# A change to a kernel

A Trainium2 kernel in raw Bass. Each change is traced through the code before it is run; then its result is given, and at the end why.

## The inputs

From the reference program:

~~~python
D_MODEL = 1024
BATCH = 1
SEQ = 128
DEPTH = 2
DEC_BATCH = 1
DEC_SEQ = 512
PAST_LEN = 128
GRID_W = 64
HEAD_DIM = 64
NA_HEADS = 8
NA_WIDTH = NA_HEADS * HEAD_DIM
FNET_GROUPS = 4
FNET_GROUP_DIM = 128
FNET_WIDTH = FNET_GROUPS * FNET_GROUP_DIM
WIN_ROWS = 8
WIN_COLS = 16
D_FF = 2816
N_SUB = 3
N_MOD = 3 * N_SUB
IN_WIDTH = 3 * NA_WIDTH + FNET_WIDTH + 2 * D_MODEL
Q_BLOCK = 128
ATTN_SCALE = HEAD_DIM ** -0.5
ALPHA = (2 * DEPTH) ** 0.25
BETA = (8 * DEPTH) ** -0.25
LN_EPS = 1e-5
NEG_INF = -1e30
kernel_name = 'hybrid_fnet_natten_macaron_deepnorm_step'
_drawn_inputs = setup_inputs
def setup_inputs(seed: int = 0) -> dict:
    key = jax.random.key(seed)
    ks = jax.random.split(key, 20)
    nrm = lambda k_, shape, s: jax.random.normal(k_, shape, jnp.float32) * s
    return {
        'x_prompt': nrm(ks[0], (BATCH, SEQ, D_MODEL), 1.0),
        'x_sample': nrm(ks[1], (DEC_BATCH, DEC_SEQ, D_MODEL), 1.0),
        'cache_k': nrm(ks[2], (DEC_BATCH, DEPTH, NA_HEADS, PAST_LEN, HEAD_DIM), 1.0),
        'cache_v': nrm(ks[3], (DEC_BATCH, DEPTH, NA_HEADS, PAST_LEN, HEAD_DIM), 1.0),
        'c': nrm(ks[4], (DEC_BATCH, D_MODEL), 1.0),
        'c_ctx': nrm(ks[5], (D_MODEL,), 1.0),
        'w_ada': nrm(ks[6], (DEPTH, D_MODEL, N_MOD * D_MODEL), 0.5 * D_MODEL ** -0.5),
        'b_ada': nrm(ks[7], (DEPTH, N_MOD * D_MODEL), 0.01),
        'ln_g': 1.0 + nrm(ks[8], (DEPTH, N_SUB, D_MODEL), 0.01),
        'ln_b': nrm(ks[9], (DEPTH, N_SUB, D_MODEL), 0.01),
        'w_ff1_up': nrm(ks[10], (DEPTH, D_MODEL, 2 * D_FF), D_MODEL ** -0.5),
        'w_ff1_down': nrm(ks[11], (DEPTH, D_FF, D_MODEL), BETA * D_FF ** -0.5),
        'w_in': nrm(ks[12], (DEPTH, D_MODEL, IN_WIDTH), D_MODEL ** -0.5),
        'rpb': nrm(ks[13], (DEPTH, NA_HEADS, 2 * WIN_ROWS - 1, 2 * WIN_COLS - 1), 0.02),
        'w_fourier': nrm(ks[14], (DEPTH, FNET_WIDTH, D_MODEL), BETA * FNET_WIDTH ** -0.5),
        'w_na_out': nrm(ks[15], (DEPTH, NA_WIDTH, D_MODEL), BETA * NA_WIDTH ** -0.5),
        'w_out': nrm(ks[16], (DEPTH, D_MODEL, D_MODEL), BETA * D_MODEL ** -0.5),
        'w_ff2_up': nrm(ks[17], (DEPTH, D_MODEL, 2 * D_FF), D_MODEL ** -0.5),
        'w_ff2_down': nrm(ks[18], (DEPTH, D_FF, D_MODEL), BETA * D_FF ** -0.5),
    }
def setup_inputs(seed=0):
    import zlib
    import numpy as np
    out = dict(_drawn_inputs(seed))
    spreads = {}
    factors = {'cache_k': 8.0, 'cache_v': 8.0, 'b_ada': 4.264, 'rpb': 8.0, 'w_na_out': 3.68}
    for name, (base, spread) in spreads.items():
        noise = np.random.default_rng([zlib.crc32(name.encode()), seed]).standard_normal(out[name].shape)
        drawn = base * np.exp(spread * noise) if base else spread * noise
        out[name] = __import__('jax').numpy.asarray(drawn.astype(out[name].dtype))
    for name, factor in factors.items():
        out[name] = (out[name] * factor).astype(out[name].dtype)
    return out
~~~

## The kernel

This version passes the check below. Parts that the changes do not touch are left out, as marked.

~~~python
import numpy as np
from contextlib import ExitStack
import concourse.bass as bass
import concourse.mybir as mybir
F32 = mybir.dt.float32
F32R = mybir.dt.float32r
BF16 = mybir.dt.bfloat16
ALU = mybir.AluOpType
ACT = mybir.ActivationFunctionType
AX_X = mybir.AxisListType.X
P = 128
D = 1024
KD = D // P
DEPTH = 2
LAT, CTX = 512, 128
T = LAT + CTX
# ... lines 17 to 38 left out
LAST_CUT = 384
LAST_SEGS = (((0, LAST_CUT, 0),), ((LAST_CUT, LAT, 0), (LAT, T, 1)))
# ... lines 41 to 56 left out
    def __init__(self, sem, per_layer, first=0):
        self.sem, self.per_layer, self.first = sem, per_layer, first
# ... lines 59 to 61 left out
    def next(self, k=1):
        self.n += k
        return self.at()
# ... lines 65 to 78 left out
def build(nc, a):
    ctx = ExitStack()
    with ctx:
        def sb(name, shape, dt=F32):
            return ctx.enter_context(nc.sbuf_tensor(name, shape, dt))
        def sem(name):
            return ctx.enter_context(nc.semaphore(name))
# ... lines 86 to 93 left out
        ada_w = sb("ada_w", [P, 2, D])
        junk = sb("junk", [P, D], BF16)
        csilu = sb("csilu", [P, 2, D])
        cst_h = sb("cst_h", [P, 4, P], F32R)
        cst_l = sb("cst_l", [P, 4, P], F32R)
        ident = sb("ident", [P, P])
        ones = sb("ones", [P, P])
        lng = sb("lng", [P, DEPTH * 3 * KD])
        lnb = sb("lnb", [P, DEPTH * 3 * KD])
        lng0 = sb("lng0", [P, DEPTH * 3 * KD])
        lnb0 = sb("lnb0", [P, DEPTH * 3 * KD])
        bada = sb("bada", [P, (1 + DEPTH * 3) * ADA_SUB])
        mods = [sb(f"mods{s}", [P, 2, ADA_SUB]) for s in range(3)]
        acc4 = sb("acc4", [P, 2, 2])
        lnm = sb("lnm", [P, 2, 2, KD])
        epsc = sb("epsc", [P, 1])
        zone_bytes = 92288
        z0 = -(-nc.sbuf_base // 32) * 32
        sb("zone", [P, zone_bytes // 4 + 8])
        def at(name, off, shape, dt=F32):
            size = 4 * int(np.prod(shape[1:]))
            assert off + size <= zone_bytes, (name, off + size)
            return nc.alloc_sbuf_tensor_at(name, shape, dt, offset=z0 + off)
        Hh = at("Hh", 51200, [P, 8, T], F32R)
        Hl = at("Hl", 71680, [P, 8, T], F32R)
        sg = at("sg", 0, [P, 2, HT])
        hf = at("hf", 2560, [P, 2, HT])
        std = at("std", 33280, [P, 2, HT])
        u32 = at("u32", 35840, [P, 8, HT])
        u32_first = at("u32_first", 0, [P, 4, HT])
        def u32_of(h, k):
            return u32[:, 2 * (k % 4) + k // 4 if h else k % 4, :]
        def u32_opening(h, k):
            return u32_of(1, k) if h else u32_first[:, k % 4, :]
        sq = at("sq", 40960, [P, 4, HT])
        total = at("total", 46080, [P, 2, HT])
        sqtotal = at("sqtotal", 48640, [P, 2, HT])
        last_std = at("last_std", 33280, [P, T])
# ... lines 132 to 137 stand in the diff
            return T - LAST_CUT if h else LAST_CUT
        def spare(name, hi, lo):
            return at(name + "_hi", hi, [P, 16, P], F32R), at(name + "_lo", lo, [P, 16, P], F32R)
        spare_f = spare("spare_f", 5120, 13312)
        snaps = at("snaps", 5120, [P, 4, HT])
        Th = at("Th", 10240, [P, 4, 4, HT], F32R)
        Tl = at("Tl", 30720, [P, 4, 4, HT], F32R)
        def token_split(x, k):
            return x[:, (0, 1, 3, 2)[k], :, :]
        def two_rows(blocks):
            return blocks.rearrange("p (a b) n -> p a (b n)", a=2)
        def operand(w, j, s):
            b = (16 * s + 4 * j) % 32
            return w[:, :, :, :].rearrange("p s b n -> p (s b) n")[:, b:b + 4, :]
        def part(r, q):
            return two_rows(w_raw[:, r, 4 * q:4 * q + 4, :])
        def part_sum(j):
            return sums_at[j // 2][:, 2 * (j % 2):2 * (j % 2) + 2, HT:HT + 256]
        def operand_source(r, j):
            kind, q = OPERANDS[j]
            return part(r, q) if kind == "part" else part_sum(q)
        spare_h = spare("spare_h", 61440, 81920)
        spare_v = spare("spare_v", 59392, 77952)
        query_hi = at("query_hi", 51200, [P, 16, P], F32R)
        query_lo = (at("query_lo0", 86144, [P, 12, P], F32R), at("query_lo1", 31232, [P, 4, P], F32R))
        def query_low(j):
            return query_lo[0][:, j, :] if j < 12 else query_lo[1][:, j - 12, :]
        spare_g = (at("spare_g_hi", 21504, [P, 16, P], F32R), None)
        u_rows = nc.alloc_sbuf_tensor_at("u_rows", [P, 2 * KD, T], F32R, offset=u0)
        def kept_block(w, j):
            hi, lo = w
            if lo is None:
                c = HT + (j % 2) * P
# ... lines 171 to 179 left out
        first_w = [at(f"first_w{i}", off, [P, D])[:, :] for i, off in enumerate(
# ... lines 181 to 210 left out
        psum = ctx.enter_context(nc.psum_tensor("psum", [P, 8, 512], F32))
        def bank(u, b, lo, hi, p0=0, p1=P):
            return psum[p0:p1, 2 * (u % 4) + b, lo:hi]
        def first_mods(i):
            return psum[:, 6 + i % 2, 4 * i:4 * i + 4]
        def mod_sums(i, g, j=None):
            c = 2 * P * (i % 2)
            return psum[HD * g:HD * g + 2, 2 + i // 2, c:c + 2 * P] if j is None else \
                psum[HD * g:HD * g + 2, 2 + i // 2, c + P * j:c + P * j + P]
        def first_mods_ready(h, k):
            return MODS_READY[k][h]
        def scores(i, w):
            return psum[:, i % 2, 0:w]
        def turned(i, lo, hi):
            return psum[:, 2 + i % 2, lo:hi]
        def head_out(n, e):
            return psum[HD * e:HD * e + HD, 4 + n % 2, 0:P]
        def heads_out(n):
            return psum[:, 4 + n % 2, 0:P]
        def piece_out(f, w):
            return psum[:, 6 + f % 2, 0:w]
# ... lines 232 to 246 left out
        s_gath = sem("bias_gathered")
        s_wload = [sem(f"w_loaded{s}") for s in range(2)]
        s_whi = sem("w_hi_done")
        s_wsplit = sem("w_split")
        s_wstart = sem("w_tile_started")
        s_aload = [sem(f"ada_loaded{s}") for s in range(2)]
        s_adone = sem("ada_chunk_done")
        s_ada0 = [sem(f"first_ada_loaded{k}") for k in range(KD)]
        s_craw = [sem(f"c_loaded{v}") for v in range(2)]
        s_bada = sem("bada_loaded")
        s_csilu = sem("csilu_done")
        s_ccol = sem("c_columns_loaded")
        s_scol = sem("c_columns_silu")
        s_eye = sem("identity_loaded")
        s_frow = sem("first_mod_rows_summed")
        s_fcopy = sem("first_mod_rows_copied")
        s_fsum = sem("first_mods_summed")
        s_first = sem("first_mods")
        s_fu = sem("first_u_rounded")
        s_scaled = sem("x_scaled")
        s_init = sem("constants_ready")
        s_full = sem("psum_full")
        s_free = sem("psum_free")
        s_func = sem("function_done")
        s_h = sem("hidden_ready")
        s_dve = sem("vector_step")
        s_mods = sem("mods_ready")
        s_u32 = sem("modulated")
        s_u = sem("u_ready")
        s_mean = sem("mean_ready")
        s_xc = sem("centred")
        s_sq = sem("squared")
        s_sum = sem("sum_ready")
# ... lines 280 to 285 stand in the diff
        s_std = sem("deviation_ready")
        s_xn = sem("normed")
        s_y = sem("post_norm_done")
        s_att = sem("attention_inputs")
        s_max = sem("max_ready")
        s_sc = sem("scores_ready")
        s_exp = sem("exp_done")
        s_o = sem("head_output_ready")
        s_scl = sem("probs_scaled")
        s_fhi = sem("fourier_piece_rounded")
        s_of = sem("head_output_stored")
        s_fill = sem("fourier_piece_ready")
        s_fev = sem("fourier_piece_stored")
        s_pt = sem("probs_transposed")
        s_ptc = sem("probs_copied")
        s_mix = sem("branch_inputs_split")
        s_mrg = sem("merged_split")
        s_kv = sem("kv_stored")
        s_out = sem("y_stored")
        s_wsum = sem("weight_sum_ready")
        s_ophi = sem("operand_hi_done")
        s_opsplit = sem("operand_split")
        s_prod = sem("product_done")
        s_snap = sem("product_copied")
        s_late = sem("late_gate_summed")
        s_add = sem("value_summed")
        s_hsum = sem("hidden_product_ready")
        s_hhi = sem("hidden_hi_done")
        s_tsum = sem("token_sum_step")
        s_thi = sem("token_sum_hi_done")
        s_tlow = sem("token_sum_split")
        def pe_met():
            nc.tensor.sem_inc(s_stands["pe"], 1)
        def act_met():
            nc.scalar.sem_inc(s_stands["act"], 1)
        def dve_met():
            nc.vector.sem_inc(s_stands["dve"], 1)
        s_stands = {e: sem("wait_taken_" + e) for e in ("pe", "act", "dve")}
        block = ctx.enter_context(nc.Block())
        def make(which, **other):
            per = dict(PER_LAYER)
            sems = dict(
                tile=s_wstart, use=s_free, full=s_full, func=s_func, h=s_h, mods=s_mods, u32=s_u32,
                sum=s_sum, added=s_added, sqsum=s_sqsum, var=s_var, std=s_std, u=s_u, mean=s_mean, xc=s_xc, sq=s_sq, xn=s_xn, y=s_y, att=s_att, max=s_max, scl=s_scl,
# ... lines 330 to 336 left out
        def _(sp):
# ... lines 338 to 383 left out
            for k in range(KD):
                blocks_done(0, k)
                sp.dma_start(a["yT"][k][:, 0:LAST_CUT], X[:, k, 0:LAST_CUT]).then_inc(s_out, 16)
            for first, n in ((0, 2), (2, 2), (6, 2), (4, 1), (5, 1)):
# ... lines 388 to 391 left out
                sp.dma_start(a["yT"][first:first + n].rearrange("k p t -> p k t")[:, :, LAST_CUT:T],
                             X[:, first:first + n, LAST_CUT:T]).then_inc(s_out, 16)
            sp.wait_ge(s_out, 16 * (KD + 5))
        @block.tensor
        def _(pe):
            C = make("tile use full h u mean sum sqsum var att sc max scl pt ptc o of fill fev mix mrg opsplit prod snap tlow".split(), u=0)
# ... lines 398 to 428 left out
            def next_use():
                pe.wait_ge(s_free, use.at(3))
# ... lines 431 to 433 left out
            def all_evacuated():
                pe.wait_ge(s_free, use.at())
# ... lines 436 to 453 left out
            def mean_of(u):
                pe.wait_ge(s_sum, C["sum"].next())
                pe.matmul(bank(u, 0, 0, HT), ones[:, :], total[:, half_no[0], :], start=True,
                          stop=True).then_inc(s_mean, 1)
                C["mean"].next()
            def variance_of(u):
                pe.wait_ge(s_sqsum, C["sqsum"].next())
                pe.matmul(bank(u, 1, 0, HT), ones[:, :], sqtotal[:, half_no[0], :], start=True,
                          stop=True).then_inc(s_var, 1)
                C["var"].next()
                half_no[0] ^= 1
            half_no = [0]
            def down_halves(nk, mh, ml, ready, spares):
                kept = []
                for h in range(2):
                    for pair in range(KD // 2):
                        u = next_use()
                        if (h, pair) == (1, 0):
                            un = next_use()
                        for b in range(2):
# ... lines 474 to 476 left out
                                    ready(h, k)
                                t, j = divmod(n * nk + k, 16)
                                if t == len(kept):
                                    kept.append(take(spares[t - 2] if t >= 2 else None))
                                wh, wl = kept_block(kept[t], j)
                                rh, rl = half(mh, ml, h)(k)
                                out = bank(u, b, 0, HT)
                                m1 = pe.matmul(out, wh, rh, start=(k == 0), stop=False)
                                if j == 0 and (t > 0) == (h == 1):
                                    started(m1)
                                pe.matmul(out, wh, rl, start=False, stop=False)
                                mm = pe.matmul(out, wl, rh, start=False, stop=(k == nk - 1))
                            if h == 1 and n == 0:
                                mean_of(un)
                            if h == 1 and n == 3:
                                variance_of(un)
                        filled(mm)
            def last_mean(u, h):
                pe.wait_ge(s_sum, C["sum"].next())
                mm = pe.matmul(bank(u, 0, 0, last_width(h)), ones[:, :], last_total[:, last_cols(h)], start=True,
                               stop=(h == 0))
                if h == 1:
                    pe.wait_ge(s_lastx, 2)
                    mm = pe.matmul(bank(u, 0, 0, last_width(h)), ones[:, :], X[:, KD - 1, last_cols(h)], start=False,
                                   stop=True)
                mm.then_inc(s_mean, 1)
                C["mean"].next()
            def last_variance(u, h):
                out = bank(u, 1, 0, last_width(h))
                if h == 0:
                    pe.wait_ge(s_sqsum, C["sqsum"].next())
                    mm = pe.matmul(out, ones[:, :], last_sqtotal[:, last_cols(h)], start=True, stop=True)
# ... lines 509 to 515 stand in the diff
            def last_down(nk, mh, ml, ready, spares):
                kept = []
                for h in range(2):
                    for pair in range(KD // 2):
                        u = next_use()
                        if (h, pair) == (1, 0):
                            un = next_use()
                        for b in range(2):
                            n = 2 * pair + b
                            for k in range(nk):
                                if n == 0:
                                    ready(h, k)
                                t, j = divmod(n * nk + k, 16)
                                if t == len(kept):
                                    kept.append(take(spares[t - 2] if t >= 2 else None))
                                wh, wl = kept_block(kept[t], j)
                                rh, rl = mh[:, k, last_cols(h)], ml[:, k, last_cols(h)]
                                out = bank(u, b, 0, last_width(h))
                                m1 = pe.matmul(out, wh, rh, start=(k == 0), stop=False)
                                if j == 0 and (t > 0) == (h == 1):
                                    started(m1)
                                pe.matmul(out, wh, rl, start=False, stop=False)
                                mm = pe.matmul(out, wl, rh, start=False, stop=(k == nk - 1))
                            if h == 1 and n == 0:
                                last_mean(un, 0)
                            if h == 1 and n == 3:
                                last_variance(un, 0)
                            if (h, n) == (1, KD - 2):
                                mm.then_inc(s_full, 1)
                        filled(mm)
# ... lines 546 to 551 stand in the diff
                    mm = stationary(tiles, [bank(u, h, 0, HT) for h in range(2)],
                                    [half(mh, ml, h) for h in range(2)], nk, ready if n == n0 else None)
                    filled(mm)
            def pairs(trips, tiles_per, uses_per, body, extra=()):
                assert tiles_per % 2 == 0 and uses_per % 4 == 0
                start = use_no[0]
                over(pe, trips, [(tile, tiles_per), (use, uses_per), (C["full"], uses_per)]
                     + list(extra), body, pe_met)
                use_no[0] = start + uses_per * trips
            def u_ready(h, k):
                pe.wait_ge(s_u, C["u"].at() + (h * KD + k + 1))
            def both(tiles, h, per_k):
                us = [next_use() for _ in tiles]
                for k in range(KD):
                    u_ready(h, k)
                    for u, t in zip(us, tiles):
                        for b in range(2):
                            wh, wl = [w[:, b * KD + k, :] for w in t]
                            rh, rl = half(Uh, Ul, h)(k)
                            out = bank(u, b, 0, HT)
                            m1 = pe.matmul(out, wh, rh, start=(k == 0), stop=False)
                            if per_k is not None:
                                per_k(m1)
                                per_k = None
                            pe.matmul(out, wh, rl, start=False, stop=False)
                            mm = pe.matmul(out, wl, rh, start=False, stop=(k == KD - 1))
                        if k == KD - 1:
                            filled(mm)
            def one(t, h, begun=0, between=None):
                u = next_use()
                for b in range(2):
                    for k in range(KD):
                        wh, wl = [w[:, b * KD + k, :] for w in t]
# ... lines 585 to 592 left out
            def first_up():
                tiles = [take(), take()]
                both(tiles, 0, started)
                un = next_use()
                mean_of(un)
                late = [take(spare_f)]
                one(late[0], 0)
                variance_of(un)
# ... lines 601 to 606 left out
            def opening():
# ... lines 608 to 618 left out
                def turn_rows(i):
# ... lines 620 to 622 left out
                    for j in range(2):
                        for g in range(2):
                            mm = pe.matmul(first_mods(i)[:, 2 * j:2 * j + 2], mod_row[:, i, j * P:(j + 1) * P],
                                           ident[:, HD * g:HD * g + 2], start=(g == 0), stop=(g == 1))
# ... lines 627 to 744 left out
            def attention(hh):
                def pair_evacuated(p):
                    back = next(b for b in range(4) if (use_no[0] - 1 - b) % 4 == p)
                    pe.wait_ge(s_free, use.at(back))
                piece = fourier_pieces()
                f0 = C["fill"].n
                for n in range(STEPS + 2):
                    if n < STEPS:
                        if n == 0:
                            pe.wait_ge(s_free, use.at(T // P))
# ... lines 755 to 761 left out
                        if j < QB:
# ... lines 763 to 766 left out
                            for e in range(2):
                                po = HD * e
                                pe.matmul(psum[:, e, 256:384], query(hh, po, hp, j),
# ... lines 770 to 792 left out
                    if 1 <= n <= STEPS:
                        if n == 1:
                            pair_evacuated(1)
                        for b in units(n - 1):
                            pe.wait_ge(s_scl, C["scl"].next())
                            for t in range(width(b) // P):
                                mm = pe.transpose(turned(b, t * P, (t + 1) * P), pr[:, b % 4, t * P:(t + 1) * P],
                                                  ident[:, :])
# ... lines 801 to 860 left out
            def fourier_pieces():
# ... lines 862 to 893 left out
                def context_channels(f):
                    ch, cl = [c[:, 2:4, :] for c in (cst_h, cst_l)]
                    for g in range(2):
                        fh, fl = [x[:, 4, g * P:(g + 1) * P] for x in (Fh, Fl)]
                        mm = products(psum[:, 6 + f % 2, 256 * g:256 * g + 256], (fh, fl), (ch, cl), True, True)
                    return mm
                def context_tokens(f, stored):
                    pe.wait_ge(s_fev, stored + f)
                    products(psum[:, 6 + f % 2, 256:258], (cst_h[:, 0, :], cst_l[:, 0, :]),
# ... lines 903 to 918 left out
            def mixing(first):
# ... lines 920 to 924 left out
                un = next_use()
                mean_of(un)
# ... lines 927 to 931 left out
                later_query(0, lambda: pe.wait_ge(s_wsplit, query_tile), between=lambda: variance_of(un))
# ... lines 933 to 992 left out
            pe.sem_inc(s_wstart, 1)
# ... lines 994 to 1000 left out
        def _(act):
            C = make("use full func mods u32 u xc sq added var std xn y att max exp pt ptc o of fill fhi mrg ada kv wraw whi wsum prod snap late add hsum tsum".split())
# ... lines 1003 to 1043 left out
            def seven_products(at, prepare):
# ... lines 1045 to 1068 left out
                act.wait_ge(s_free, use.at())
# ... lines 1070 to 1096 left out
                round_tile()
                round_token_sums(3)
                first_operands()
                ada_pair()
            def down_tiles(pairs):
                for i in range(2):
                    round_tile()
                    ada_pair()
                    ada_pair()
                    if i == 0:
                        round_tile()
                    else:
                        first_operands()
                    for _ in range(2, pairs[i]):
                        ada_pair()
            def load_ada(chunk, s):
                act.dma_start(ada_w[:, s, :], a["ada"][chunk]).then_inc(s_aload[s], 16)
            def ada_pair():
                for s in (1, 0):
                    c = C["ada"].at()
                    if not isinstance(c, int):
                        c = act.snap(c)
                    act.wait_ge(s_adone, c)
                    load_ada(c + FIRST_ADA, s)
                    C["ada"].next()
            def last_squares(h):
                for k in range(KD):
                    act.wait_ge(s_xc, C["xc"].next())
                    if h == 0 and k >= 4:
                        act.wait_ge(s_added, C["added"].next())
                    slot = k % 4 if h == 0 else k
                    act.activation(last_sq[h][:, slot, :], X[:, k, last_cols(h)], ACT.Square).then_inc(s_sq, 1)
                    C["sq"].next()
# ... lines 1130 to 1136 stand in the diff
            def last_finish(l, s, h):
                for k in range(KD - 2 * h):
                    act.wait_ge(s_xn, C["xn"].next())
                    C["u32"].next()
                    col = l * (3 * KD) + (s * KD + k)
                    x = X[:, k, last_cols(h)]
                    act.activation(x, x, ACT.Identity, bias=lnb[:, col:col + 1], scale=lng[:, col:col + 1])                        .then_inc(s_y, 1)
                    C["y"].next()
                if h == 1:
                    for c in ("xn", "u32", "y"):
                        C[c].next(2)
                    C["u"].next(2 * KD)
            def last_sublayer(l, s, spares, late):
                round_tile()
                act.wait_ge(s_free, use.at())
                for i, spare in enumerate(spares):
                    round_tile(1 + i, spare)
                for _ in range(late):
                    ada_pair()
                skip(KD // 2 + 1)
                last_squares(0)
                last_deviation(use_no[0], 0)
                act.wait_ge(s_mods, C["mods"].next())
                last_finish(l, s, 0)
                skip(KD // 2 - 1)
                last_squares(1)
                last_deviation(use_no[0], 1)
                last_finish(l, s, 1)
            def squares(h):
                for k in range(KD):
                    act.wait_ge(s_xc, C["xc"].next())
                    if k >= 4:
                        act.wait_ge(s_added, C["added"].next())
# ... lines 1170 to 1172 left out
            def deviation(u, h):
                act.wait_ge(s_var, C["var"].next())
                act.activation(std[:, h, :], bank(u, 1, 0, HT), ACT.Sqrt, bias=epsc[:, 0:1]).then_inc(s_std, 1)
# ... lines 1176 to 1178 left out
            def finish(l, s, h, between=None):
                for k in range(KD):
                    act.wait_ge(s_xn, C["xn"].next())
                    C["u32"].next()
                    if (l, s) != (DEPTH - 1, 2):
                        act.wait_ge(s_u, C["u"].at() + (KD if h else k - 3))
                        for lo, hi, v in SEGS[h]:
                            i = act.activation(u32_of(h, k)[:, lo - h * HT:hi - h * HT], X[:, k, lo:hi], ACT.Identity,
                                               bias=lnm[:, v, 1, k:k + 1], scale=lnm[:, v, 0, k:k + 1])
# ... lines 1188 to 1190 left out
                    act.activation(X[:, k, h * HT:(h + 1) * HT], X[:, k, h * HT:(h + 1) * HT], ACT.Identity,
                                   bias=lnb[:, col:col + 1], scale=lng[:, col:col + 1]).then_inc(s_y, 1)
# ... lines 1193 to 1197 left out
            def last_products(l, s, spares, more, late):
                round_tile()
                act.wait_ge(s_free, use.at())
# ... lines 1201 to 1217 left out
            def gate_half():
                u = use_no[0]
                act.wait_ge(s_full, C["full"].next())
                act.wait_ge(s_free, use.at(1))
# ... lines 1222 to 1241 left out
            def opening():
                def first_input(h, k):
# ... lines 1244 to 1249 left out
                    for lo, hi, v in SEGS[h]:
                        q = act.activation(u32_opening(h, k)[:, lo - h * HT:hi - h * HT], X[:, k, lo:hi],
                                           ACT.Identity, bias=mods[0][:, v, k:k + 1],
# ... lines 1253 to 1260 left out
                act.dma_start(ident[:, :], a["eye"]).then_inc(s_eye, 16)
                act.wait_ge(s_init, 1)
                act.activation(warm[:, :], epsc[:, :], ACT.Silu)
# ... lines 1264 to 1330 left out
            def attention(hh, after_first):
                for n in range(STEPS + 2):
# ... lines 1333 to 1336 left out
                    if n < STEPS:
                        for i in units(n):
                            w = width(i)
                            act.wait_ge(s_max, C["max"].next())
                            act.activation(pr[:, i % 4, 0:w], pr[:, i % 4, 0:w], ACT.Exp, bias=stat[:, i % 8, 0:1],
# ... lines 1342 to 1397 left out
            def mixing(l):
# ... lines 1399 to 1403 left out
                act.wait_ge(s_free, use.at())
# ... lines 1405 to 1412 left out
                act.wait_ge(s_free, use.at())
# ... lines 1414 to 1417 left out
                act.wait_ge(s_free, use.at(-1))
# ... lines 1419 to 1424 left out
                act.wait_ge(s_free, use.at())
# ... lines 1426 to 1458 left out
        def _(dve):
            C = make("use full func h mods u32 u mean sum sq sqsum added std xc xn att kv max sc exp scl of fhi fill fev pt o mix mrg ada dve whi ophi opsplit wsum prod snap late add hsum hhi tsum thi tlow".split())
# ... lines 1461 to 1491 left out
            def weight_sums():
                r = op_raw[0]
                dve.wait_ge(s_opsplit, C["opsplit"].at())
                mark(dve.tensor_tensor(part_sum(0), part(r, 2), part(r, 3), ALU.add), "wsum")
                dve.wait_ge(s_wsum, C["wsum"].at())
                mark(dve.tensor_tensor(part_sum(1), part_sum(0), part(r, 0), ALU.subtract), "wsum")
                mark(dve.tensor_tensor(part_sum(2), part(r, 0), part(r, 2), ALU.subtract), "wsum")
                dve.wait_ge(s_wsum, C["wsum"].at(1))
                mark(dve.tensor_tensor(part_sum(3), part(r, 1), part_sum(1), ALU.subtract), "wsum")
# ... lines 1501 to 1505 left out
            def token_sums(k):
# ... lines 1507 to 1509 left out
                def done(out, a, b, op, after=None):
                    if after is not None:
                        dve.wait_ge(s_tsum, after)
                    mark(dve.tensor_tensor(out, a, b, op), "tsum")
# ... lines 1514 to 1531 left out
            def mark(i, name):
                i.then_inc(C[name].sem, 1)
                C[name].next()
            def free(i):
                i.then_inc(s_free, 1)
                use.next()
                use_no[0] += 1
            def ada_pair(target, where, loaded, at=None):
                for s in range(2):
                    dve.wait_ge(s_aload[s], loaded)
                    link(dve.tensor_tensor_reduce(junk[:, :], ada_w[:, s, :], csilu[:, 0, :], 1.0, 0.0, ALU.mult,
                                                  ALU.add, acc4[:, 0, s:s + 1]))
                    i = dve.tensor_tensor_reduce(junk[:, :], ada_w[:, s, :], csilu[:, 1, :], 1.0, 0.0,
                                                 ALU.mult, ALU.add, acc4[:, 1, s:s + 1])
# ... lines 1546 to 1549 left out
            def finish_gate(m, q, weight):
# ... lines 1551 to 1553 left out
                if weight != 1.0:
                    link(dve.tensor_scalar(m[:, :, 2 * KD:], m[:, :, 2 * KD:], weight, None, ALU.mult))
            def finish_mods(m, q, ln=None):
# ... lines 1557 to 1560 left out
                if ln is not None:
                    link(i)
                    for v in range(2):
                        g, b = [t[:, bass.ds(ln, KD)] for t in (lng0, lnb0)]
                        dve.tensor_tensor(lnm[:, v, 0, :], m[:, v, KD:2 * KD], g, ALU.mult)
                        link(dve.tensor_tensor(lnm[:, v, 1, :], m[:, v, KD:2 * KD], b, ALU.mult))
                        i = dve.tensor_tensor(lnm[:, v, 1, :], lnm[:, v, 1, :], m[:, v, 0:KD], ALU.add)
                mark(i, "mods")
                dve.wait_ge(s_mods, C["mods"].at())
            def split_u(h, k):
# ... lines 1571 to 1573 left out
                mark(dve.tensor_tensor(Ul[:, k, cols], u32_of(h, k), Uh[:, k, cols].bitcast(F32),
                                       ALU.subtract), "u")
            def add_pair(m, h, pair):
                u, acc = use_no[0], total[:, h, :]
                dve.wait_ge(s_full, C["full"].next())
                for b in range(2):
                    n = 2 * pair + b
                    for lo, hi, v in SEGS[h]:
                        x = X[:, n, lo:hi]
                        i = dve.scalar_tensor_tensor(x, bank(u, b, lo - h * HT, hi - h * HT),
                                                     m[:, v, 2 * KD + n:2 * KD + n + 1], x, ALU.mult, ALU.add)
                free(i)
                dve.wait_ge(s_free, use.at())
# ... lines 1587 to 1589 left out
                else:
# ... lines 1591 to 1594 left out
                    else:
                        mark(i, "sum")
            def centre(u, h):
                acc = sqtotal[:, h, :]
                dve.wait_ge(s_mean, C["mean"].next())
                def centred(k):
                    x = X[:, k, h * HT:(h + 1) * HT]
                    mark(dve.tensor_tensor(x, x, bank(u, 0, 0, HT), ALU.subtract), "xc")
                def add(k):
# ... lines 1604 to 1609 left out
                    if k == KD - 1:
                        mark(i, "sqsum")
                    else:
                        mark(i, "added")
# ... lines 1614 to 1618 left out
            def normalise(h, between=None, last=False):
                dve.wait_ge(s_std, C["std"].next())
                free(dve.reciprocal(std[:, h, :], std[:, h, :]))
                dve.wait_ge(s_free, use.at())
                def normed(k):
                    x = X[:, k, h * HT:(h + 1) * HT]
                    mark(dve.tensor_tensor(x, x, std[:, h, :], ALU.mult), "xn")
# ... lines 1626 to 1638 left out
            def last_products(l, s, next_q, spares, more, places, late=()):
                nxt = (s + 1) % 3
                dve.wait_ge(s_free, use.at())
# ... lines 1642 to 1657 left out
            def last_add(m, h, b, u):
                n = b
                for lo, hi, v in LAST_SEGS[h]:
                    x, c = X[:, n, lo:hi], last_cols(h).start
                    i = dve.scalar_tensor_tensor(x, bank(u, n % 2, lo - c, hi - c), m[:, v, 2 * KD + n:2 * KD + n + 1], x,
                                                 ALU.mult, ALU.add)
                return i
            def last_add_pair(m, h, pair):
                u, acc = use_no[0], last_total[:, last_cols(h)]
                x0, x1 = [X[:, 2 * pair + b, last_cols(h)] for b in range(2)]
                dve.wait_ge(s_full, C["full"].next())
                if (h, pair) == (1, KD // 2 - 1):
                    last_add(m, h, KD - 2, u).then_inc(s_lastx, 1)
                    dve.wait_ge(s_lastx, 1)
                    mark(dve.tensor_tensor(acc, acc, x0, ALU.add), "sum")
# ... lines 1673 to 1675 left out
                    dve.sem_inc(s_free, 1)
# ... lines 1677 to 1681 left out
                dve.wait_ge(s_free, use.at())
                if pair == 0:
                    link(dve.tensor_tensor(acc, x0, x1, ALU.add))
                else:
# ... lines 1686 to 1689 left out
                    else:
                        mark(i, "sum")
            def last_centre(u, h):
                acc = last_sqtotal[:, last_cols(h)]
                dve.wait_ge(s_mean, C["mean"].next())
                def centred(k):
                    x = X[:, k, last_cols(h)]
                    mark(dve.tensor_tensor(x, x, bank(u, 0, 0, last_width(h)), ALU.subtract), "xc")
                def add(k):
                    if k == 1:
                        C["sq"].next()
                    dve.wait_ge(s_sq, C["sq"].next())
                    if k > 1:
                        dve.wait_ge(s_added, C["added"].at())
                    i = dve.tensor_tensor(acc, last_sq[h][:, 0, :] if k == 1 else acc, last_sq[h][:, k % 4, :], ALU.add)
                    if k == KD - 1:
                        mark(i, "sqsum")
                    else:
                        mark(i, "added")
                def add_two(k):
                    dve.wait_ge(s_sq, C["sq"].at(-(k + 2)))
                    dve.tensor_tensor(last_sq[h][:, k, :], last_sq[h][:, k, :], last_sq[h][:, k + 1, :], ALU.add)                        .then_inc(s_lastadd, 1)
                for k in range(KD):
                    centred(k)
                    if h == 0 and k >= 2:
                        add(k - 1)
                    if h == 1 and k in (3, 5, 7):
                        add_two(k - 3)
                if h == 0:
                    add(KD - 1)
                else:
                    add_two(KD - 2)
                    C["sq"].next(KD)
                    C["added"].next(KD - 2)
# ... lines 1724 to 1735 stand in the diff
                m = mods[s]
                dve.wait_ge(s_free, use.at())
                low_tile()
                for pair in range(KD // 2):
                    last_add_pair(m, 0, pair)
                    if pair < len(spares):
                        low_tile(spares[pair])
                    if 2 - len(late) <= pair < 2:
                        late[pair - 2]()
                    if pair == 2:
                        finish_mods(mods[(s + 1) % 3], next_q, l * (3 * KD) + s * KD)
                last_centre(use_no[0] + 1, 0)
                last_add_pair(m, 1, 0)
                last_reciprocal(0)
                last_normed(0, (0, 1))
                last_add_pair(m, 1, 1)
                last_normed(0, range(2, 6))
                last_add_pair(m, 1, 2)
                last_add_pair(m, 1, 3)
                last_normed(0, (6, 7))
                last_centre(use_no[0], 1)
                last_reciprocal(1)
                last_normed(1, range(KD))
                dve.wait_ge(s_xn, C["xn"].at())
                for k in range(KD - 2, KD):
                    x, col = X[:, k, last_cols(1)], l * (3 * KD) + (s * KD + k)
                    dve.tensor_scalar(x, x, lng[:, col:col + 1], lnb[:, col:col + 1], ALU.mult, ALU.add)\
                        .then_inc(s_lasty, 1)
            def down(m, n_of, count, ada, lows):
                for n in range(count):
                    if n % 2 == 0:
                        lows[n // 2]()
                    if n < len(ada):
                        ada[n]()
                    residual(m, n_of(n))
            def residual(m, n):
                    u = use_no[0]
                    dve.wait_ge(s_full, C["full"].next())
                    dve.wait_ge(s_free, use.at())
                    for h in range(2):
                        for lo, hi, v in SEGS[h]:
                            x = X[:, bass.ds(n, 1), lo:hi].rearrange("p a n -> p (a n)")
                            g = m[:, v, bass.ds(n + 2 * KD, 1)]
                            i = dve.scalar_tensor_tensor(x, bank(u, h, lo - h * HT, hi - h * HT), g, x,
                                                         ALU.mult, ALU.add)
# ... lines 1781 to 1796 left out
            def product():
# ... lines 1798 to 1800 left out
                free(dve.tensor_tensor(hf[:, b, :], sg[:, b, :], bank(use_no[0], 0, 0, HT), ALU.mult))
                return b
            def hidden(b, at, h):
                dve.wait_ge(s_free, use.at())
# ... lines 1805 to 1808 left out
                mark(dve.tensor_tensor(hl, hf[:, b, :], hh.bitcast(F32), ALU.subtract), "h")
            def evacuate(at, h):
                hidden(product(), at, h)
            def hidden_product(h):
                dve.wait_ge(s_func, C["func"].next())
                mark(dve.tensor_tensor(hf[:, h, :], sg[:, h, :], hf[:, h, :], ALU.mult), "hsum")
            def hidden_low(at, h):
                hh, hl = [t[:, at, h * HT:(h + 1) * HT] for t in (Hh, Hl)]
                dve.wait_ge(s_hhi, C["hhi"].next())
                mark(dve.tensor_tensor(hl, hf[:, h, :], hh.bitcast(F32), ALU.subtract), "h")
            def seven_products(at, operands):
# ... lines 1820 to 1825 left out
                mark(dve.tensor_tensor(hf[:, 0, :], snaps[:, 0, :], z, ALU.add), "add")
                dve.wait_ge(s_snap, C["snap"].at(-4))
                mark(dve.tensor_tensor(snaps[:, 3, :], snaps[:, 3, :], snaps[:, 1, :], ALU.add), "late")
# ... lines 1829 to 1834 left out
                mark(dve.tensor_tensor(hf[:, 1, :], snaps[:, 2, :], y, ALU.add), "add")
# ... lines 1836 to 1842 left out
                dve.sem_inc(s_free, 2)
# ... lines 1844 to 1868 left out
            def opening(chunks):
# ... lines 1870 to 1887 left out
                def condition_sums(v, k):
                    if v == 0:
                        dve.wait_ge(s_ada0[k], 32)
                    for j in range(2):
# ... lines 1892 to 1894 left out
                        dve.tensor_tensor_reduce(junk[:, :], first_w[2 * k + j], csilu[:, v, :], 1.0, start_at,
                                                 ALU.mult, ALU.add, mods[0][:, v, j * KD + k:j * KD + k + 1])\
# ... lines 1897 to 1917 left out
                dve.sem_inc(s_adone, 1)
# ... lines 1919 to 1939 left out
                dve.tensor_scalar(lng[:, 0:n], lng[:, 0:n], ALPHA, None, ALU.mult)
                dve.tensor_scalar(lnb[:, 0:n], lnb[:, 0:n], ALPHA, None, ALU.mult).then_inc(s_init, 1)
# ... lines 1942 to 1987 left out
            def attention(hh):
                bias_at = {}
                for n in range(STEPS + 2):
                    if 1 <= n <= STEPS:
                        for b in units(n - 1):
                            dve.wait_ge(s_exp, C["exp"].next())
                            dve.reciprocal(stat[:, b % 8, 3:4], stat[:, b % 8, 2:3]).then_inc(s_dve, 1)
                            C["dve"].next()
                        for b in units(n - 1):
                            dve.wait_ge(s_dve, C["dve"].at(1 - b % 2))
                            w = width(b)
                            mark(dve.tensor_scalar(pr[:, b % 4, 0:w], pr[:, b % 4, 0:w], stat[:, b % 8, 3:4], None,
                                                   ALU.mult), "scl")
                    if n in (3, 6):
                        low_tile()
                    if n < STEPS:
                        for i in units(n):
# ... lines 2005 to 2014 left out
                            mark(dve.tensor_tensor_reduce(pr[:, i % 4, 0:w], scores(i, w), b, 1.0, BIG, ALU.add, ALU.min,
# ... lines 2016 to 2034 left out
            def store_piece(hh, f):
# ... lines 2036 to 2045 left out
                else:
                    dve.tensor_copy(y32[:, 2 * hh:2 * hh + 2, 4], psum[:, 6 + f % 2, 256:258])
                    i = dve.tensor_copy(y32[:, 2 * hh:2 * hh + 2, LAT:T],
                                        piece_out(f, 256).rearrange("p (g n) -> p g n", g=2))
                mark(i, "fev")
# ... lines 2051 to 2063 left out
            def rows(dst, h, scale):
                dve.wait_ge(s_full, C["full"].next())
                for b in range(2):
                    i = dve.tensor_scalar(dst[:, b, h * HT:(h + 1) * HT], bank(use_no[0], b, 0, HT), scale, None,
                                          ALU.mult)
                free(i)
            def later_query_rows(h):
                dve.wait_ge(s_full, C["full"].next())
                for b in range(2):
                    i = dve.tensor_scalar(OT[:, 2 + b, h * HT:(h + 1) * HT], bank(use_no[0], b, 0, HT), -ATTN_SCALE,
                                          None, ALU.mult)
# ... lines 2075 to 2092 left out
            def mixing(l):
# ... lines 2094 to 2131 left out
                mark(dve.tensor_tensor(Yl[:, :, :], y32[:, :, :], Yh[:, :, :].bitcast(F32), ALU.subtract), "mix")
                base = C["ada"].n - l * (3 * ADA_SUB)
                def gates(i):
                    for pair in range(2):
                        for e in range(4):
# ... lines 2137 to 2140 left out
                            dve.wait_ge(s_free, use.at())
                            dve.sem_inc(s_free, 1)
# ... lines 2143 to 2148 left out
                        for m in range(2):
                            for h in range(2):
# ... lines 2151 to 2153 left out
                                dve.tensor_tensor(s[:, 0, :], s[:, 0, :], bank(u, 0, 0, HT), ALU.mult)
                                free(dve.tensor_tensor(s[:, 1, :], s[:, 1, :], bank(u, 1, 0, HT), ALU.mult))
                                dve.wait_ge(s_free, use.at())
# ... lines 2157 to 2160 left out
                                mark(dve.tensor_tensor(ml, s[:, 0, :], mh.bitcast(F32), ALU.subtract), "mrg")
# ... lines 2162 to 2167 left out
            dve.drain().then_inc(s_free, 4)
            dve.sem_inc(s_add, 1)
            dve.sem_inc(s_mrg, 4)
            dve.memset(ones[:, :], 1.0 / D)
            dve.memset(mod_row[:, :, :], 0.0)
            dve.memset(epsc[:, :], LN_EPS).then_inc(s_init, 1)
# ... lines 2174 to 2181 left out
PER_LAYER = dict(
    tile=TILES, use=USES, full=USES - 6 - 4 * SEVEN, func=112, h=88, mods=3, u32=NORMS, u=NORMS, mean=6, sum=6, sqsum=6,
    added=6 * (KD - 2), var=6, std=6, xc=NORMS, sq=NORMS, xn=NORMS, y=NORMS, att=96, sc=UNITS, max=UNITS, exp=UNITS, scl=UNITS,
# ... lines 2185 to 2245 left out
def arrays_of(x):
    lat = x["x_sample"][0].reshape(ROWS, GRID_W, D).transpose(1, 0, 2).reshape(LAT, D)
# ... lines 2248 to 2250 left out
    ada = x["w_ada"].transpose(0, 2, 1).reshape(DEPTH * 3 * ADA_SUB, P, D)
# ... lines 2252 to 2254 left out
    return {
# ... lines 2256 to 2260 left out
        "ada": np.concatenate([ada, np.zeros((FIRST_ADA + 1, P, D), np.float32)]),
# ... lines 2262 to 2275 left out
def outputs_of(r):
    y = np.asarray(r["yT"]).reshape(D, T).T
    y_s = y[:LAT].reshape(GRID_W, ROWS, D).transpose(1, 0, 2).reshape(1, LAT, D)
    y_p = y[LAT:].reshape(1, CTX, D)
# ... lines 2280 to 2292 left out
~~~

## The check

Each version is built for the chip and then run in the instruction-level simulator with its race detector on. The run must end, and the outputs must be finite and agree with the reference within bounds. A version can fail by a data race, a semaphore race, a deadlock, NaN or inf, wrong values, a read of memory that it has not written, or a refusal by the build. The simulator fills memory that was never written with NaN and refuses most reads of bytes that still belong to an earlier tile.

## Change 1, to the kernel above

~~~diff
--- before.py
+++ after.py
@@ -132,6 +132,9 @@
         last_total = at("last_total", 46080, [P, T])
         last_sqtotal = at("last_sqtotal", 48640, [P, T])
         last_sq = (at("last_sq0", 35840, [P, 4, LAST_CUT]), at("last_sq1", 51200, [P, KD, T - LAST_CUT]))
+        last_dev = last_sqtotal[:, LAST_CUT:LAST_CUT + 2]
+        last_inv = last_sqtotal[:, LAST_CUT + 2:LAST_CUT + 4]
+        last_diag = last_std[:, LAST_CUT:T].rearrange("p (t n) -> p t n", t=2)
         def last_cols(h):
             return slice(LAST_CUT * h, T if h else LAST_CUT)
         def last_width(h):
@@ -280,6 +283,9 @@
         s_added = sem("square_added")
         s_sqsum = sem("square_sum_ready")
         s_lastadd = sem("last_squares_added")
+        s_lastinv = sem("last_inverse_ready")
+        s_lastdiag = sem("last_diagonal_ready")
+        s_lastturn = sem("last_inverse_spread")
         s_lastx = sem("last_block_ready")
         s_lasty = sem("last_blocks_by_vector")
         s_var = sem("variance_ready")
@@ -509,7 +515,9 @@
                 else:
                     for i in range(4):
                         pe.wait_ge(s_lastadd, i + 1)
-                        mm = pe.matmul(out, ones[:, :], last_sq[1][:, 2 * i, :], start=(i == 0), stop=(i == 3))
+                        for t in range(2):
+                            mm = pe.matmul(bank(u, t, 300, 301), last_sq[1][:, 2 * i, t * P:(t + 1) * P], ones[:, 0:1],
+                                           start=(i == 0), stop=(i == 3))
                     C["sqsum"].next()
                 mm.then_inc(s_var, 1)
                 C["var"].next()
@@ -546,6 +554,10 @@
                 un = next_use()
                 last_mean(un, 1)
                 last_variance(un, 1)
+                for t in range(2):
+                    pe.wait_ge(s_lastdiag, t + 1)
+                    mm = pe.matmul(bank(un, 1, t * P, (t + 1) * P), ones[:, :], last_diag[:, t, :], start=True, stop=True)
+                mm.then_inc(s_lastturn, 1)
             def down(nk, mh, ml, n0, n1, tiles, ready=None):
                 for n in range(n0, n1):
                     u = next_use()
@@ -1130,7 +1142,9 @@
                 C["added"].next(2 if h == 0 else KD - 2)
             def last_deviation(u, h):
                 act.wait_ge(s_var, C["var"].next())
-                act.activation(last_std[:, last_cols(h)], bank(u, 1, 0, last_width(h)), ACT.Sqrt, bias=epsc[:, 0:1])                    .then_inc(s_std, 1)
+                out, var = (last_std[:, last_cols(0)], bank(u, 1, 0, LAST_CUT)) if h == 0 else \
+                    (last_dev, psum[:, 2 * (u % 4):2 * (u % 4) + 2, 300])
+                act.activation(out, var, ACT.Sqrt, bias=epsc[:, 0:1]).then_inc(s_std, 1)
                 C["std"].next()
                 use.next()
                 use_no[0] += 1
@@ -1724,12 +1738,25 @@
                     C["sqsum"].next()
             def last_reciprocal(h):
                 dve.wait_ge(s_std, C["std"].next())
+                if h == 1:
+                    dve.reciprocal(last_inv, last_dev).then_inc(s_lastinv, 1)
+                    dve.wait_ge(s_lastinv, 1)
+                    for t in range(2):
+                        dve.tensor_scalar(last_diag[:, t, :], ident[:, :], last_inv[:, t:t + 1], float(D), ALU.mult,
+                                          ALU.mult).then_inc(s_lastdiag, 1)
+                    dve.wait_ge(s_lastturn, 1)
+                    return
                 free(dve.reciprocal(last_std[:, last_cols(h)], last_std[:, last_cols(h)]))
                 dve.wait_ge(s_free, use.at())
             def last_normed(h, ks):
+                inverse = bank(use_no[0], 1, 0, T - LAST_CUT) if h else last_std[:, last_cols(0)]
                 for k in ks:
                     x = X[:, k, last_cols(h)]
-                    mark(dve.tensor_tensor(x, x, last_std[:, last_cols(h)], ALU.mult), "xn")
+                    mark(dve.tensor_tensor(x, x, inverse, ALU.mult), "xn")
+                    if h == 1 and k == KD - 1:
+                        dve.sem_inc(s_free, 1)
+                        use.next()
+                        use_no[0] += 1
                     C["u"].next()
                     C["u32"].next()
             def last_sublayer(l, s, next_q, spares, late):
~~~

### Trace

1. The diff, hunk by hunk.
 - Views: `last_dev` is `last_sqtotal[:, 384:386]`, `last_inv` is `last_sqtotal[:, 386:388]`, and `last_diag` is `last_std[:, 384:640]` seen as [P, 2, 128].
 - Semaphores: `s_lastinv`, `s_lastdiag` and `s_lastturn` are new.
 - PE `last_variance`, h = 1: four matmuls into `bank(u, 1, 0, 256)` become eight one-column matmuls into column 300 of `bank(u, 0)` and `bank(u, 1)`.
 - PE, end of `last_down`: two matmuls from `last_diag` into `bank(un, 1, 0..256)`, then `s_lastturn`.
 - ACT `last_deviation`: for h = 1, Sqrt over column 300 of two banks into `last_dev`.
 - DVE `last_reciprocal` and `last_normed`: reciprocal of [P, 2], two diagonals, a wait, multiplication from PSUM, and a sequencer increment of `s_free`.

2. Bytes of the views. `last_total` covers 46080 to 48640 in the zone and `last_sqtotal` covers 48640 to 51200. `last_dev` and `last_inv` start at 48640 + 1536 = 50176 and end at 50192. Does h = 1 still use `last_sqtotal[:, 384:]`? `last_centre` forms `acc` from it but only `add` uses `acc`, and h = 1 calls `add_two` only. `last_sq1` starts at 51200. `last_diag` is 34816 to 35840, the columns the old deviation used; `last_sq0` starts at 35840. No overlap arises.

3. Arithmetic of the variance. `last_sq[1][:, 2*i, t*P:(t+1)*P]` is stationary, K = 128 channels by M = 128 tokens, and `ones[:, 0:1]` holds 1/D. The output is [128 tokens, 1]: token 384 + 128t + p lands on partition p of bank t. Slots 0, 2, 4, 6 hold pair sums, so i = 0..3 cover all eight blocks. Each t opens its own bank with `start` at i = 0, so no group clears the other's bits. In bank (u, 0) the opening matmul clears bits only; the Trainium skill's PSUM page says data outside the written bytes stays, so the mean's values survive.

4. Arithmetic of the spread. The diagonal is `ident * inv * D`; `ones` gives (1/D) times the column sum, so row m, column n equals inv[n] on all partitions. Both t write different columns of bank 1 and neither accumulates further, so the second `start` costs nothing. Values are right if memory accesses are ordered.

5. Which bank holds the mean while the variance is summed? PE runs `last_mean(un, 1)` then `last_variance(un, 1)` with the same `un`. The mean is in `bank(un, 0, 0, 256)`, physical bank 2*(un % 4). DVE's `last_centre(use_no[0], 1)` reads `bank(u, 0, 0, last_width(h))` once for each k from 0 to 7. With t = 0, `bank(u, t, 300, 301)` is physical bank 2*(un % 4) as well: the same bank, all four quadrants.

6. Order between the two. The DVE loop runs `centred(0)`, `centred(1)`, `centred(2)`, `centred(3)`, then at k = 3 `add_two(0)`, whose add increments `s_lastadd` to 1. It goes on with `centred(4)`, `centred(5)`, `add_two(2)` (to 2), `centred(6)`, `centred(7)`, `add_two(4)` (to 3), and after the loop `add_two(6)` (to 4).
 PE at i = 0 does `pe.wait_ge(s_lastadd, 1)` and then writes column 300 of bank (u, 0). That wait covers `centred(0)` to `centred(3)` at most. `centred(4)` and `centred(5)` still read columns 0 to 255 of that bank, with no wait on PE in between.
 At i = 1 the wait is for 2, while `centred(6)` and `centred(7)` are still to come. Only i = 2 and 3 come after `centred(7)`.

7. Is there another line that orders them? `centred(4)` waits on nothing of PE's; its data wait `s_mean` is at the top of `last_centre`. `add_two` waits on `s_sq` from ACT, not on PE. PE's next signals, `s_var` and `s_lastturn`, come after all eight matmuls. So the pair is unordered. The byte ranges differ: columns 300 and 0 to 255. Does that excuse it? The PSUM page says a TensorE write and a VectorE read of one bank and quadrant collide even on disjoint columns, raise `PSUM_COLLISION` and return wrong data to the reader. The version before put the variance in `bank(u, 1)`, a different bank, so no such pair existed for this half.

8. The other new accesses. ACT reads column 300 of both banks after `s_var`, which is attached to t = 1, i = 3; matmuls complete in program order, so t = 0 is complete too. That follows `s_lastadd` at 4, hence after `centred(7)`. The input is [P, 2] with a 512-element step inside the partition, fp32, and the output is [P, 2] in SBUF: legal for ScalarE.

9. DVE then waits `s_std`, writes `last_inv`, waits `s_lastinv` at 1 before using it as a scalar, and builds `last_diag` with one increment for each t. PE waits 1 then 2. Can PE write bank 1 while ACT still reads it? No: `s_std` is attached to that activation and precedes the diagonals. DVE reads the spread after `s_lastturn`, attached to the last matmul.

10. `last_normed(1, ...)` has one PSUM input and one SBUF input, which is legal. `dve.sem_inc(s_free, 1)` is a sequencer increment that can precede the last read. Printed uses after it in this final half are only the wait on `s_xn` and the `tensor_scalar` tail, so nothing printed reuses the bank. `use` advances by one on DVE and one on ACT, as before. The absolute waits 1 and 2 fit if the last sublayer runs once, as the existing `s_lastx` and `s_lastadd` waits also require.

11. Weighing. No cycle appears: PE waits on DVE's diagonal, DVE on ACT's root, ACT on PE's variance. The fault met first is in step 6: PE writes the mean's bank at column 300 while DVE still has up to four centring reads of that bank, unordered on every schedule. The forecast is a PSUM bank conflict reported as a data race. The remaining doubt is whether the detector judges by bank or by bytes.

Verdict before the run: it fails with a data race (chance of passing: 10 in 100).

### Result

The version failed with a data race.

~~~text
PsumBankConflict: PSUM bank conflict (core 0): PE WRITE(psum) and the earlier DVE READ(psum) both use PSUM bank 6, partitions 0-31, and nothing orders them: the earlier instruction is DVE instruction #3842 and engine PE is only synchronized with DVE instructions through #3840.
Prior Instruction I-25916 : DVE TensorTensor out=[dt.float32@X_set+3584:[[5120, 128], [1, 256]]] in=[dt.float32@X_set+3584:[[5120, 128], [1, 256]], dt.float32@psum_set+3072:[[4096, 128], [1, 256]]] op=AluOpType.subtract  update:S[centred]++1
Current Instruction I-13771 :  PE Matmult wait:S[last_squares_added]>=1 out=[dt.float32@psum_set+3372:[[4096, 128], [1, 1]]] in=[dt.float32@ones_set:[[128, 128], [1, 1]], dt.float32@last_sq1_65_set:[[2048, 128], [1, 128]]] start_tensor_calc=True stop_tensor_calc=False tile_size=(128, 128) tile_position=(0, 0) 
~~~

## Trying a fix

Steps 5 to 7 found this fault. The PE write at psum_set+3372 is column 300 of bank 6, released by last_squares_added >= 1; DVE instruction #3842 is centred(5) reading bank 6, while PE is synchronized through #3840 only. A repair must hold PE until centred(7), which count 3 follows.

~~~diff
--- before.py
+++ after.py
@@ -515,5 +515,5 @@
                 else:
                     for i in range(4):
-                        pe.wait_ge(s_lastadd, i + 1)
+                        pe.wait_ge(s_lastadd, max(i + 1, 3))
                         for t in range(2):
                             mm = pe.matmul(bank(u, t, 300, 301), last_sq[1][:, 2 * i, t * P:(t + 1) * P], ones[:, 0:1],
~~~

Count 3 comes from `add_two(4)`, issued after `centred(7)`, so every centring read of bank 6 precedes the first write of column 300. Count 4 still guards slot 6. DVE reaches all four increments without waiting on these matmuls, so no cycle arises. Banks, flags and counts stay as they were. The remaining risk is a second fault in the diagonal, the PSUM multiplication or the early `s_free` increment; steps 8 to 10 found none. Chance of passing: 90 in 100.

The patched version passed the check.

The run confirms the wait: `max(i + 1, 3)` cures the fault in simulation; the patched version was not run on a chip. It gives up the overlap of the i = 0 and 1 matmuls with `centred(4)` to `centred(7)`, and also holds back their t = 1 halves, which do not write the mean's bank. "A repair must hold PE until centred(7)" is too strong: sums placed outside the mean's bank need no such wait.

## Why change 1 failed

The rule comes from the message and the Trainium skill's PSUM page: accesses of two engines to one bank and quadrant must be ordered, even on different columns. Before the change the same waits were enough, since the variance of this half went to `bank(u, 1)`, away from the mean. By the PSUM page an overlap would harm a chip: `PSUM_COLLISION` and wrong data for the reader. On a chip this was not run.

The trace in hindsight. Steps 5 and 6 decided it, and both hold: the first gave the shared bank, the second the reads left open by a wait for 1. Step 7 rightly treated columns 300 and 0 to 255 as no excuse. The closing doubt, "whether the detector judges by bank or by bytes", is settled: it reports a bank conflict for disjoint columns. Step 10 rests on left-out lines and on the condition "if the last sublayer runs once"; the failure did not test it, and the patched version, which keeps those lines, passed.

To carry over. When a change places a new matmul output in free columns of a PSUM bank, list every other engine's reads and writes in the same quadrants of that bank and check that each is ordered before or after the matmul. Disjoint columns do not protect the pair.
